# A change to a kernel

A Trainium2 kernel in raw Bass. Each change is traced through the code before it is run; then its result is given, and at the end why.

## The inputs

From the reference program:

~~~python
D_MODEL = 2048
BATCH = 1
SEQ = 256
DEPTH = 1
DEC_BATCH = 8
DEC_SEQ = 4
PAST_LEN = 256
PAGE_SIZE = 128
HEAD_DIM = 128
N_HEADS_TOTAL = D_MODEL // HEAD_DIM
N_HEADS_B = N_HEADS_TOTAL // 2
N_GROUPS_A = N_HEADS_TOTAL - N_HEADS_B
W_B = N_HEADS_B * HEAD_DIM
W_A = N_GROUPS_A * HEAD_DIM
D_MIX = W_A + W_B
CHUNK = 128
MOBA_BLOCK = 256
MOBA_TOPK = 3
MOBA_GATHER_ROWS = 64
NUM_BUCKETS = 32
MAX_DISTANCE = 1024
CONV_W = 3
D_FF = ((8 * D_MODEL // 3 + 127) // 128) * 128
ALPHA = (2 * DEPTH) ** 0.25
BETA = (8 * DEPTH) ** -0.25
LN_EPS = 1e-5
NEG_INF = -1e30
kernel_name = 'hymba_gmlp_moba_convffn_decoder_step'
_drawn_inputs = setup_inputs
def setup_inputs(seed: int = 0) -> dict:
    key = jax.random.key(seed)
    ks = jax.random.split(key, 32)
    f32 = jnp.float32
    n_pages = PAST_LEN // PAGE_SIZE
    n_used = DEC_BATCH * n_pages
    n_phys = n_used + max(1, n_used // 4)
    def nrm(k, shape, s):
        return jax.random.normal(k, shape, f32) * s
    page_table = jax.random.permutation(ks[0], n_phys)[:n_used].reshape(DEC_BATCH, n_pages).astype(jnp.int32)
    return {
        'x_prompt': nrm(ks[1], (BATCH, SEQ, D_MODEL), 1.0),
        'x_sample': nrm(ks[2], (DEC_BATCH, DEC_SEQ, D_MODEL), 1.0),
        'cache_k': nrm(ks[3], (DEPTH, n_phys, PAGE_SIZE, N_HEADS_B, HEAD_DIM), 1.0),
        'cache_v': nrm(ks[4], (DEPTH, n_phys, PAGE_SIZE, N_HEADS_B, HEAD_DIM), 1.0),
        'state_ffn_conv': nrm(ks[5], (DEPTH, DEC_BATCH, CONV_W - 1, 2 * D_FF), 1.0),
        'page_table': page_table,
        'c_prompt': nrm(ks[6], (BATCH, D_MODEL), 1.0),
        'c_sample': nrm(ks[7], (DEC_BATCH, D_MODEL), 1.0),
        'w_ada': nrm(ks[8], (DEPTH, D_MODEL, 6 * D_MODEL), 0.5 * D_MODEL ** -0.5),
        'b_ada': nrm(ks[9], (DEPTH, 6 * D_MODEL), 0.02),
        'w_in': nrm(ks[10], (DEPTH, D_MODEL, 3 * W_B + 2 * W_A), D_MODEL ** -0.5),
        'ln_sgu_g': 1.0 + nrm(ks[11], (DEPTH, W_A), 0.1),
        'ln_sgu_b': nrm(ks[12], (DEPTH, W_A), 0.02),
        'w_s': nrm(ks[13], (DEPTH, N_GROUPS_A, CHUNK, CHUNK), CHUNK ** -0.5),
        'b_s': 1.0 + nrm(ks[14], (DEPTH, N_GROUPS_A, CHUNK), 0.1),
        'rel_bias': nrm(ks[15], (NUM_BUCKETS, N_HEADS_B), 0.5),
        'norm_a_g': 1.0 + nrm(ks[16], (DEPTH, W_A), 0.1),
        'norm_b_g': 1.0 + nrm(ks[17], (DEPTH, W_B), 0.1),
        'w_out': nrm(ks[18], (DEPTH, D_MIX, D_MODEL), BETA * D_MIX ** -0.5),
        'ln1_g': 1.0 + nrm(ks[19], (DEPTH, D_MODEL), 0.1),
        'ln1_b': nrm(ks[20], (DEPTH, D_MODEL), 0.02),
        'w_up': nrm(ks[21], (DEPTH, D_MODEL, 2 * D_FF), D_MODEL ** -0.5),
        'w_conv': nrm(ks[22], (DEPTH, CONV_W, 2 * D_FF), CONV_W ** -0.5),
        'b_conv': nrm(ks[23], (DEPTH, 2 * D_FF), 0.02),
        'w_down': nrm(ks[24], (DEPTH, D_FF, D_MODEL), BETA * D_FF ** -0.5),
        'ln2_g': 1.0 + nrm(ks[25], (DEPTH, D_MODEL), 0.1),
        'ln2_b': nrm(ks[26], (DEPTH, D_MODEL), 0.02),
    }
def setup_inputs(seed=0):
    import zlib
    import numpy as np
    out = dict(_drawn_inputs(seed))
    spreads = {}
    factors = {'ln_sgu_b': 2.905,
     'b_s': 6.115,
     'norm_a_g': 5.522,
     'norm_b_g': 5.584,
     'ln1_b': 2.878,
     'b_conv': 8.0,
     'ln2_b': 2.907}
    for name, (base, spread) in spreads.items():
        noise = np.random.default_rng([zlib.crc32(name.encode()), seed]).standard_normal(out[name].shape)
        drawn = base * np.exp(spread * noise) if base else spread * noise
        out[name] = __import__('jax').numpy.asarray(drawn.astype(out[name].dtype))
    for name, factor in factors.items():
        out[name] = (out[name] * factor).astype(out[name].dtype)
    return out
~~~

## The kernel

This version passes the check below. Parts that the changes do not touch are left out, as marked.

~~~python
import math
from contextlib import ExitStack
import concourse.bass as bass
import numpy as np
from concourse import mybir
F32 = mybir.dt.float32
F32R = mybir.dt.float32r
I32 = mybir.dt.int32
ALU = mybir.AluOpType
ACT = mybir.ActivationFunctionType
AX = mybir.AxisListType
P = 128
D = 2048
SEQ = 256
NSEQ, TOK = 8, 4
SAMP = NSEQ * TOK
ROWS = SEQ + SAMP
HEADS = 8
PAST = 256
# ... lines 20 to 27 left out
SCALE = float(P) ** -0.5
# ... lines 29 to 34 left out
SLAB = 2 * 4 * P
# ... lines 36 to 70 left out
PARTS = {1: (1,), 2: (2, 3), 3: (4, 5), 5: (6, 7)}
# ... lines 72 to 80 left out
TURN_AT = {UNIT_END[q] + 1: q for q in UNIT_END}
# ... lines 82 to 85 left out
C_ID, C_TRI, C_M32, C_MP, C_MN, C_BD = 0, 128, 256, 512, 544, 576
C_ALL = 608
# ... lines 88 to 111 left out
class Steps:
    def __init__(self, eng, sem):
        self.eng, self.sem, self.n, self.it, self.per, self.start = eng, sem, 0, None, 0, 0
    def link(self, ins):
        self.n += 1
        ins.then_inc(self.sem, 1)
        self.eng.wait_ge(self.sem, self.n if self.it is None else self.it * self.per + self.n)
# ... lines 119 to 124 left out
def decoder_layer_program(nc, io, n_phys):
    with ExitStack() as ctx:
# ... lines 127 to 143 left out
        cst, _ = place("cst", [P, C_ALL])
        ones, _ = place("ones", [P, P])
# ... lines 146 to 159 left out
        proj, o_proj = place("proj", [P, 40 * ROWS])
# ... lines 161 to 172 left out
        RRa, _ = place("RRa", [P, SEQ], over=o_hl + 17408)
        RRd, _ = place("RRd", [P, SAMP], over=o_h + 4384)
# ... lines 175 to 182 left out
        SBi, _ = place("SBi", [P, 2 * ROWS], over=o_h)
        E4, _ = place("E4", [P, 2 * TOK], over=o_h + 2304)
        Qm, _ = place("Qm", [P, 2 * 256], over=o_h + 2336)
        Ls, _ = place("Ls", [P, 2 * ROWS], over=o_h + 4608)
        PTs, _ = place("PTs", [P, 4 * P], over=o_h + 6912)
        TB, _ = place("TB", [P, HEADS * 256], over=o_h + 9216)
        PN, _ = place("PN", [SAMP, 2 * P], over=o_h + 17408)
# ... lines 190 to 205 left out
        ps = ctx.enter_context(nc.psum_tensor("ps", [P, 8, 512], F32))
# ... lines 207 to 235 left out
        sq_part, sq_ready, m_ready, mH_ready, m_split = (
            sem("sq_part"), sem("sq_ready"), sem("m_ready"), sem("mH_ready"), sem("m_split"))
# ... lines 238 to 246 left out
        JOBS = {}
        def take(pe, job, bank, it=0, per=0):
            if taken[bank]:
                pe.wait_ge(bank_free[bank], taken[bank] + it * per)
            JOBS[job] = (bank, done[bank], taken[bank], per)
            taken[bank] += 1
            return ps[:, bank, :]
        def fill(ins, job):
            done[JOBS[job][0]] += 1
            ins.then_inc(bank_full[JOBS[job][0]], 1)
        def filled(eng, job, it=0):
            bank, n, _, per = JOBS[job]
            eng.wait_ge(bank_full[bank], n + 1 + it * per)
            return ps[:, bank, :]
        def release(ins, job):
            ins.then_inc(bank_free[JOBS[job][0]], 1)
        def released(eng, job, it=0):
            bank, _, n, per = JOBS[job]
            eng.wait_ge(bank_free[bank], n + 1 + it * per)
        def tile(t, k, lo=0, hi=ROWS):
            return t[:, k * ROWS + lo:k * ROWS + hi]
        def tiles(t, k, n, lo=0, hi=ROWS):
# ... lines 269 to 273 left out
        def spread(ap, *dims):
            return bass.AP(ap.tensor, ap.offset, [list(ap.ap[0])] + [list(d) for d in dims])
# ... lines 276 to 296 left out
        def in_done(eng, p):
            for t in range(4):
                released(eng, ("in", LAST, 4 * p + t))
        def root_at(a, lo):
            return (RRd[:, :] if lo else RRa[:, :]) if a == 0 else RRb[:, lo:SEQ if lo == 0 else ROWS]
        block = ctx.enter_context(nc.Block())
        @block.tensor
        def _(pe):
            def products(s, i, rhs_hi, rhs_lo, banks, first, last, ktiles=2, taking=None):
                pe.wait_ge(split_done, s + 1)
                n = len(banks)
                for t in range(n):
                    for kk in range(ktiles):
# ... lines 310 to 316 left out
                        mm = nc.tensor.matmul(out, wH[:, w:w + P], rhs_hi(kk), start=False, stop=stop)
                        if kk == ktiles - 1 and t == n - 1:
                            mm.then_inc(used, 1)
                        elif stop:
                            mm.then_inc(tile_done, 1)
            def ada_slab(slot, turn, k, copies, bank=6):
                if k == 0:
                    pe.wait_ge(adaS_ready, copies)
                pe.wait_ge(ada_in[slot], turn * 16 + 16)
                src = ada_slot(slot)
                for c in range(4):
                    mm = nc.tensor.matmul(ps[32 * c:32 * c + 32, bank, 0:256], cT[:, 32 * k:32 * k + 32],
                                          src[:, 256 * c:256 * (c + 1)], start=(k == 0), stop=(k == ADA_STEPS - 1))
                mm.then_inc(ada_used, 1)
            def ada_half_slab(slot, turn, j, copies, bank):
                if j == 0 and copies:
                    pe.wait_ge(adaS_ready, copies)
                pe.wait_ge(ada_in[slot], turn * 16 + 16)
                src = ada_slot(slot)
                for kk in range(2):
                    k = 2 * j + kk
                    for c in range(4):
                        mm = nc.tensor.matmul(ps[32 * c:32 * c + 32, bank, 0:P], cT[:, 32 * k:32 * k + 32],
                                              src[:, 512 * kk + P * c:512 * kk + P * (c + 1)], start=(k == 0), stop=(k == ADA_STEPS - 1))
                mm.then_inc(ada_used, 1)
            def ada_next(a):
# ... lines 343 to 345 left out
                if a == MOD_UNITS[2][0]:
                    released(pe, "bias")
                if a == MOD_UNITS[U_SC2][0]:
                    released(pe, "s PN")
# ... lines 350 to 356 left out
            def ada_turn(copies, job, it=0, per=0, blocks=2, bank=7):
                pe.wait_ge(adaS_ready, copies + 1)
                b = take(pe, job, bank, it, per)
                for j in range(blocks):
                    mm = nc.tensor.transpose(b[:, j * P:(j + 1) * P], adaS[:, j * P:(j + 1) * P], ident)
                fill(mm, job)
            def gate_rows(half):
                pe.wait_ge(ws_ready, 2)
                b = take(pe, ("ws", half), 7)
                fill(nc.tensor.matmul(b, ones[:, :], wsT[:, half * 512:(half + 1) * 512], start=True, stop=True), ("ws", half))
            def turn_va(r, hg, bank):
                pe.wait_ge(gelu_ready, hg + 1)
                job, n = ("va", r, hg), P if r < 2 else SAMP
                b = take(pe, job, bank)
                for h in range(4):
                    mm = nc.tensor.transpose(b[0:n, h * P:(h + 1) * P], tile(proj, 32 + 4 * hg + h, r * P, r * P + n), ident)
                fill(mm, job)
            def turn_v(r, hg, bank):
                in_done(pe, 4 + hg)
                job, n = ("v", r, hg), P if r < 2 else SAMP
                b = take(pe, job, bank)
                for h in range(4):
                    mm = nc.tensor.transpose(b[0:n, h * P:(h + 1) * P], tile(proj, 16 + 4 * hg + h, r * P, r * P + n), ident)
                fill(mm, job)
            def gates(c, gg, bank):
                pe.wait_ge(va_ready, c + 1)
                b = take(pe, ("gate", c, gg), bank)
                for g in range(4 * gg, 4 * gg + 4):
                    mm = nc.tensor.matmul(b[:, (g % 4) * P:(g % 4 + 1) * P], (VA0, VA1)[c][:, g * P:(g + 1) * P],
                                          wsT[:, g * P:(g + 1) * P], start=True, stop=True)
                fill(mm, ("gate", c, gg))
            def decode_gates(bank):
                pe.wait_ge(va_ready, 3)
                b = take(pe, "gate decode", bank)
                for g in range(HEADS):
                    mm = nc.tensor.matmul(b[:, g * SAMP:(g + 1) * SAMP], VAs[0:SAMP, g * P:(g + 1) * P],
                                          bd[0:SAMP, g * SAMP:(g + 1) * SAMP], start=True, stop=True)
                fill(mm, "gate decode")
            def sum_squares(job, bank, ready, parts, lo, hi):
                pe.wait_ge(sq_ready, ready)
                b = take(pe, job, bank)
# ... lines 398 to 403 stand in the diff
            pe.wait_ge(small_in, 16 * 2)
            ada_turn(0, ("turn", 0), blocks=1)
            for i, (c, g, half) in enumerate(IN_SLABS):
                k0, nk = CHUNKS[c]
                k = k0 + 2 * half
                if g == 0:
                    pe.wait_ge(h_ready, k // 2 + 1)
                banks = [(4 * g + t) % 5 for t in range(4)]
                products(i, i, lambda kk: tile(hH, (k + kk) % H_SLOTS), lambda kk: tile(hL, (k + kk) % H_SLOTS), banks, half == 0, half == nk // 2 - 1,
                         taking=lambda t: take(pe, ("in", c, 4 * g + t), banks[t]))
                bursts_after(i)
                if i == 2:
                    pe.wait_ge(bias_in, 32)
                    b = take(pe, "bias", 5)
                    fill(nc.tensor.matmul(b[0:HEADS, 0:REL_N], rbias[:, :], hot[:, :], start=True, stop=True), "bias")
# ... lines 419 to 434 left out
                if i == 72:
                    gates(0, 0, 5)
                    gates(0, 1, 7)
                if i == 74:
                    gates(1, 0, 6)
                if i == 75:
                    gates(1, 1, 5)
# ... lines 442 to 456 stand in the diff
                fill(nc.tensor.matmul(b[:, P:3 * P], q(P, 2 * P), k(0, 2 * P), start=True, stop=True), ("S", h))
            def past_scores(n):
                pe.wait_ge(kv_in[n % 2], 32 * (n // 2 + 1))
                pe.wait_ge(qm_ready, n + 1)
                for h in range(HEADS):
                    hh, hq = divmod(h, 4)
                    keys = KV[n % 2][:, :].rearrange("p (g h c) -> p g h c", g=PAGES, h=HEADS)[:, :, h, :]
                    mm = nc.tensor.matmul(ps[32 * hq:32 * hq + 32, 6 + hh, 0:PAST], Qm[:, (n % 2) * 256 + h * 32:(n % 2) * 256 + (h + 1) * 32],
# ... lines 465 to 471 stand in the diff
                                          tile(proj, 8 + h, SEQ, ROWS), start=True, stop=True)
                fill(mm, "S new")
            def turn_probabilities(h):
                pe.wait_ge(prob_ready, h + 1)
                b = take(pe, ("PT", h), 4)
                for j in range(3):
                    o = (h % 2) * 384 + j * P
                    mm = nc.tensor.transpose(b[:, j * P:(j + 1) * P], Pp[:, o:o + P], ident)
                fill(mm, ("PT", h))
            def attend(h):
                b = take(pe, ("PV", h), 5)
                released(pe, ("PT", h))
                o = (h % 2) * 384
                nc.tensor.matmul(b[:, 0:2 * P], Vrm[:, h * P:(h + 1) * P], PTp[:, o:o + 2 * P], start=True, stop=False)
                fill(nc.tensor.matmul(b[:, P:2 * P], Vrm[:, 1024 + h * P:1024 + (h + 1) * P], PTp[:, o + 2 * P:o + 3 * P],
                                      start=False, stop=True), ("PV", h))
            def out_slab(n):
                g, j = divmod(n, 2)
                pe.wait_ge(m_split, 4 * j + 4)
                products(S_OUT + n, n, lambda kk: mix_hi(4 * j + kk), lambda kk: mix_lo(4 * j + kk), OUT_BANKS, j == 0, j == 1, ktiles=4,
                         taking=lambda t: take(pe, ("out a", g, t), OUT_BANKS[t]))
            def past_values(n):
# ... lines 494 to 496 left out
                for kt in range(2):
                    for h in range(HEADS):
                        hh, hq = divmod(h, 4)
                        o = (n % 2) * 512 + ((2 * hh + kt) * 4 + hq) * 32
                        mm = nc.tensor.matmul(ps[32 * hq:32 * hq + 32, hh, 0:P], PTm[:, o:o + 32],
                                              KV[buf][:, kt * 1024 + h * P:kt * 1024 + (h + 1) * P],
                                              start=(n == 0 and kt == 0), stop=False)
# ... lines 504 to 512 stand in the diff
            new_scores()
            for h in range(1, HEADS):
                if h >= 2:
                    scores(h)
# ... lines 517 to 522 stand in the diff
            out_slab(7)
            turn_probabilities(HEADS - 1)
            attend(HEADS - 2)
            pe.wait_ge(s_prob, 1)
            b = take(pe, "s PT", 7)
            for hh in range(2):
                for kt in range(2):
                    mm = nc.tensor.transpose(b[:, (2 * hh + kt) * P:(2 * hh + kt + 1) * P], Ls[:, hh * ROWS + kt * P:hh * ROWS + (kt + 1) * P], ident)
            fill(mm, "s PT")
            b = take(pe, "s PN", 6)
            for hh in range(2):
                mm = nc.tensor.transpose(b[0:SAMP, hh * P:(hh + 1) * P], Ls[:, hh * ROWS + PAST:(hh + 1) * ROWS], ident)
            fill(mm, "s PN")
            out_slab(8)
            attend(HEADS - 1)
            take(pe, "O 0", 0)
            take(pe, "O 1", 1)
# ... lines 540 to 542 left out
            sum_squares("sum b", 4, 3, [tile(proj, k, 0, SEQ) for k in (8, 14, 15)], 0, SEQ)
# ... lines 544 to 554 left out
            released(pe, "s PN")
            for h in range(HEADS):
                hh, hq = divmod(h, 4)
                mm = nc.tensor.matmul(ps[32 * hq:32 * hq + 32, hh, 0:P], PN[0:SAMP, hh * P + 32 * hq:hh * P + 32 * hq + 32],
                                      Vn[0:SAMP, h * P:(h + 1) * P], start=False, stop=True)
                if h == 3:
                    fill(mm, "O 0")
            fill(mm, "O 1")
            out_slab(14)
            released(pe, "O 0")
            released(pe, "O 1")
            b = take(pe, "OT", 5)
            nc.tensor.transpose(b[:, 0:P], OS[:, 0:P], ident)
            fill(nc.tensor.transpose(b[:, P:2 * P], OS[:, P:2 * P], ident), "OT")
            out_slab(15)
            sum_squares("sum s", 4, 4, [RRb[:, SEQ:ROWS]], SEQ, ROWS)
            bursts_after(S_OUT + 15)
            def turn_rows(g, ln):
                pe.wait_ge(s4_ready, 4 * ln + g + 1)
                for r, bank in enumerate((4, 5, 7)):
                    n = P if r < 2 else SAMP
                    b = take(pe, ("rows", ln, g, r), bank)
                    for t in range(4):
                        mm = nc.tensor.transpose(b[0:n, t * P:(t + 1) * P], tile(S4, t, r * P, r * P + n), ident)
                    fill(mm, ("rows", ln, g, r))
            def spread_rows(ln):
                pe.wait_ge(ln_root, ln + 1)
                for j in range(2):
# ... lines 583 to 585 left out
                    for r in range(3):
                        n, at = P if r < 2 else SAMP, 142 + 3 * j + r
                        mm = nc.tensor.matmul(b[:, r * P:r * P + n], spread(small[0:n, at:at + 1], [0, P]), ident[0:n, 0:n], start=True, stop=True)
                    fill(mm, ("ln", ln, j))
            def turn_back():
                for r in range(3):
                    released(pe, ("rows", 1, 3, r))
                for t in range(4):
                    b = take(pe, ("back", t), (2, 3, 6, 4)[t])
                    for r in range(3):
                        n = P if r < 2 else SAMP
                        mm = nc.tensor.transpose(b[:, r * P:r * P + n], last_rows[r][:, t * P:(t + 1) * P], ident[0:n, 0:n])
# ... lines 598 to 675 left out
        def _(sp):
# ... lines 677 to 693 left out
            for i in range(-1, S_UP[0]):
# ... lines 695 to 697 left out
                if issued <= A_LATE < limit:
                    sp.wait_ge(kv_used, 2 * NSEQ)
# ... lines 700 to 743 left out
        def _(act):
            def eps_col(i):
                return small[:, 140 + i:141 + i]
            def hi(s, n4, slot, cols=SLAB):
# ... lines 748 to 751 left out
                nc.scalar.activation(wH[:, o:o + cols], raw[:, o:o + cols], ACT.Copy).then_inc(hi_done, 1)
# ... lines 753 to 755 left out
            def ada_copy(upto, bank=6, turn=None, cols=256):
# ... lines 757 to 759 left out
                nc.scalar.activation(adaS[:, 0:cols], ps[:, bank, 0:cols], ACT.Copy).then_inc(adaS_ready, 1)
# ... lines 761 to 763 left out
            def h_hi(p):
                act.wait_ge(h32_ready, p + 1)
                nc.scalar.activation(tiles(hH, 2 * p % H_SLOTS, 2), tiles(H32, p % 2 * 2, 2), ACT.Copy).then_inc(hH_ready, 1)
            def gelu(k, p):
                in_done(act, p)
                v = proj[:, k * ROWS:(k + 4) * ROWS]
# ... lines 770 to 772 left out
            def copy_va(r, hg):
                b = filled(act, ("va", r, hg))
                n = P if r < 2 else SAMP
                release(nc.scalar.activation(va_rows(r)[:, hg * 512:(hg + 1) * 512], b[0:n, :], ACT.Copy), ("va", r, hg))
            def scale_va(r):
                n = P if r < 2 else SAMP
                nc.scalar.activation(va_rows(r), va_rows(r), ACT.Identity, scale=small[0:n, 42 + r:43 + r],
                                     bias=small[0:n, 45 + r:46 + r]).then_inc(va_ready, 1)
            def copy_v(r, hg):
                b = filled(act, ("v", r, hg))
                dst = Vrm[:, r * 1024 + hg * 512:r * 1024 + (hg + 1) * 512] if r < 2 else Vn[0:SAMP, hg * 512:(hg + 1) * 512]
                release(nc.scalar.activation(dst, b if r < 2 else b[0:SAMP, :], ACT.Copy), ("v", r, hg))
            def square_a(lo, hi_col, ready):
                act.wait_ge(gm_ready, ready)
                return nc.scalar.activation(tiles(proj, 32, 8, lo, hi_col), tiles(proj, 24, 8, lo, hi_col), ACT.Square)
            def sgu_step(i):
# ... lines 789 to 805 left out
                if i == 70:
                    act.wait_ge(var_ready, 3)
                    nc.scalar.activation(small[:, 42:45], spread(small[:, 37:38], [2, 3]), ACT.Sqrt, bias=eps_col(0)).then_inc(va_sd, 1)
                if i == 71:
                    act.wait_ge(va_rs, 1)
                    scale_va(0)
                    scale_va(1)
                if i == 72:
                    scale_va(2)
                if i == 76:
# ... lines 816 to 831 stand in the diff
                act.wait_ge(logit_ready, h + 1)
                o = (h % 2) * 384
                nc.scalar.activation(Pp[:, o:o + P], Lp[:, o:o + P], ACT.Exp, bias=small[:, 50 + 2 * (h % 2):51 + 2 * (h % 2)],
                                     accum_out=small[:, 54 + 2 * (h % 2):55 + 2 * (h % 2)])
                nc.scalar.activation(Pp[:, o + P:o + 384], Lp[:, o + P:o + 384], ACT.Exp, bias=small[:, 51 + 2 * (h % 2):52 + 2 * (h % 2)],
                                     accum_out=small[:, 55 + 2 * (h % 2):56 + 2 * (h % 2)]).then_inc(exp_ready, 1)
            def copy_turned(g):
                b = filled(act, ("PT", g))
                o = (g % 2) * 384
                release(nc.scalar.activation(PTp[:, o:o + 384], b[:, 0:384], ACT.Copy), ("PT", g))
            def attended(g):
                b = filled(act, ("PV", g))
# ... lines 844 to 865 stand in the diff
                    exponentials(h)
                copy_turned(HEADS - 2)
                out_step(7)
                act.wait_ge(s_logit, 1)
                for hh in range(2):
                    e = nc.scalar.activation(Ls[:, hh * ROWS:(hh + 1) * ROWS], Ls[:, hh * ROWS:(hh + 1) * ROWS], ACT.Exp,
                                             bias=small[:, 58 + hh:59 + hh], accum_out=small[:, 60 + hh:61 + hh])
                e.then_inc(s_exp, 1)
                copy_turned(HEADS - 1)
                attended(HEADS - 2)
                b = filled(act, "s PT")
                release(nc.scalar.activation(PTs[:, :], b, ACT.Copy), "s PT")
# ... lines 878 to 881 left out
                root(1, "sum b", 0, SEQ)
# ... lines 883 to 886 left out
                for k in range(12, 16):
                    mix_hi_at(k)
                out_step(12)
                out_step(13)
                out_step(14)
                b = filled(act, "OT")
                rows = b[:, 0:256].rearrange("p (h c) -> p h c", h=8)
                nc.scalar.activation(tiles(proj, 8, 8, SEQ, ROWS), rows, ACT.Square).then_inc(sq_part, 1)
# ... lines 895 to 901 stand in the diff
            act.dma_start(xT[:, 0:4 * ROWS], io["xT"][:, 0:4 * ROWS]).then_inc(x_in, 16)
            act.wait_ge(c_in, 16)
            nc.scalar.activation(cT[:, :], cT[:, :], ACT.Silu).then_inc(c_silu, 1)
            unit_copy(0)
            hi(0, 0, 0)
            hi(1, 0, 1)
            h_hi(0)
            hi(2, 0, 2)
            for i in range(IN_N + 1):
# ... lines 911 to 913 left out
                if i < IN_GROUPS:
                    for t in range(4):
# ... lines 916 to 920 left out
                        release(nc.scalar.activation(tile(proj, k), ps[:, k % 5, 0:ROWS], ACT.Copy), ("in", 0, k))
                if i == 7:
                    act.dma_start(xT[:, 4 * ROWS:], io["xT"][:, 4 * ROWS:]).then_inc(x_rest_in, 16)
                for late in (1, 2):
                    parts = PARTS.get(TURN_AT.get(i - late), ())
                    if len(parts) >= late:
                        h_hi(parts[late - 1])
# ... lines 928 to 937 left out
            def copy_sum(g, ln):
                act.wait_ge(s4_ready, 4 * ln + g + 1)
                if ln:
                    for t in range(4):
                        k = 4 * g + t
                        y = nc.scalar.activation(tile(xT, k), tile(S4, t), ACT.Copy, scale=vec[:, V_G2 + k:V_G2 + k + 1])
                else:
                    y = nc.scalar.activation(tiles(xT, 4 * g, 4), tiles(S4, 0, 4), ACT.Copy)
                y.then_inc(s4_copied, 1)
            out_rest()
            def deviation(ln):
                act.wait_ge(ln_var, ln + 1)
                nc.scalar.activation(small[:, 130:133], spread(small[:, 135:136], [2, 3]), ACT.Sqrt, bias=eps_col(1)).then_inc(ln_sd, 1)
            copy_sum(3, 0)
            deviation(0)
            for c in range(8):
# ... lines 954 to 956 left out
                for t in range(1 if c == 0 else 2):
                    k = 2 * c + t
                    s, o = (SC2 + k) * MODS, (SH2 + k) * MODS
                    y = nc.scalar.activation(tile(H2, 2 * (c % 2) + t, 0, SEQ), tile(xT, k, 0, SEQ), ACT.Identity,
                                             scale=modT[:, s:s + 1], bias=modT[:, o:o + 1])
# ... lines 962 to 964 left out
                nc.scalar.activation(tiles(hH, 2 * c, 2), tiles(H2, 2 * (c % 2), 2), ACT.Copy).then_inc(h2H, 1)
# ... lines 966 to 969 left out
            def affine(c):
                for k in (2 * c, 2 * c + 1):
                    y = nc.scalar.activation(tile(xT, k), tile(xT, k), ACT.Identity, scale=vec[:, V_G1 + k:V_G1 + k + 1],
                                             bias=vec[:, V_B1 + k:V_B1 + k + 1])
# ... lines 974 to 988 left out
            def up_silu(G, gg, halves=2):
# ... lines 990 to 993 left out
                nc.scalar.activation(tiles(ffH, gg * 2, halves), tiles(Ff, 0, halves), ACT.Copy).then_inc(ffH_ready, 1)
# ... lines 995 to 1045 left out
            def scale_last(r):
                n, b = P if r < 2 else SAMP, filled(act, ("rows", 1, 3, r))
                release(nc.scalar.activation(last_rows[r][:, :], b[0:n, :], ACT.Identity, scale=small[0:n, 142 + r:143 + r],
                                             bias=small[0:n, 145 + r:146 + r]), ("rows", 1, 3, r))
# ... lines 1050 to 1052 left out
            for k in range(12):
                y = nc.scalar.activation(tile(WN, k), b[:, 0:ROWS], ACT.Identity, scale=vec[:, V_G2 + k:V_G2 + k + 1],
                                         bias=vec[:, V_B2 + k:V_B2 + k + 1])
# ... lines 1056 to 1059 left out
            for t in range(4):
                k, b = 12 + t, filled(act, ("back", t))
                y = nc.scalar.activation(tile(xT, k), b[:, 0:ROWS], ACT.Identity, scale=vec[:, V_G2 + k:V_G2 + k + 1],
                                         bias=vec[:, V_B2 + k:V_B2 + k + 1])
# ... lines 1064 to 1066 left out
        def _(dve):
            steps = Steps(dve, dve_step)
            vec_tt, vec_ts, vec_stt = nc.vector.tensor_tensor, nc.vector.tensor_scalar, nc.vector.scalar_tensor_tensor
            def lo(s, slot, cols=SLAB):
# ... lines 1071 to 1094 left out
            def modulate(p):
                slot, k = p % 2 * 2, 2 * p
                dp, dd = tiles(H32, slot, 2, 0, SEQ), by_seq(tiles(H32, slot, 2, SEQ, ROWS), 2)
                scale, shift = mods(16 + k, 2), mods(k, 2)
# ... lines 1099 to 1101 left out
                vec_tt(dd, dd, shift[1], ALU.add).then_inc(h32_ready, 1)
# ... lines 1103 to 1105 left out
            def mask_gates():
# ... lines 1107 to 1109 left out
                vec_tt(w, w, spread(cst[:, C_TRI:C_TRI + P], [0, HEADS], [1, P]), ALU.mult).then_inc(ws_ready, 1)
                w = bd[:, :].rearrange("p (g t) -> p g t", g=HEADS)
                vec_tt(w, w, spread(cst[0:SAMP, C_BD:C_BD + SAMP], [0, HEADS], [1, SAMP]), ALU.mult).then_inc(ws_ready, 1)
# ... lines 1113 to 1137 left out
            def gate_decode():
                b = filled(dve, "gate decode")
                for g in range(HEADS):
                    o = b[:, g * SAMP:(g + 1) * SAMP].rearrange("p (n t) -> p n t", t=TOK)
                    ins = vec_stt(o, o, vec[:, V_SG + g:V_SG + g + 1], spread(BS[:, g * P:g * P + 1], [0, NSEQ], [1, TOK]), ALU.mult, ALU.add)
                steps.link(ins)
                u = tiles(proj, 24, 8, SEQ, ROWS)
                release(vec_tt(u, u, b[:, 0:256].rearrange("p (g t) -> p g t", g=HEADS), ALU.mult), "gate decode")
                released(dve, "gate decode")
                dve.sem_inc(gm_ready, 1)
            def invert_root(a, job, lo_col):
                released(dve, job)
                rr = root_at(a, lo_col)
                steps.link(nc.vector.reciprocal(rr, rr))
            def norm_prompt(a, half):
                m = tiles(proj, (24, 0)[a] + 4 * half, 4, 0, SEQ)
                return vec_tt(m, m, spread(root_at(a, 0)[:, 0:1], [0, 4], [1, SEQ]), ALU.mult)
            def norm_samples(a):
                m = tiles(proj, (24, 0)[a], 8, SEQ, ROWS)
                return vec_tt(m, m, spread(root_at(a, SEQ)[:, 0:1], [0, 8], [1, SAMP]), ALU.mult)
            def sgu_step(i):
# ... lines 1159 to 1170 left out
                if i == 68:
                    steps.link(va_statistics(0, 1))
                    nc.vector.bn_aggr(small[:, 36:38], small[:, 0:12]).then_inc(var_ready, 1)
                if i == 69:
                    va_statistics(1, 1)
                    steps.link(va_statistics(2, 1))
                    nc.vector.bn_aggr(small[:, 38:40], small[:, 12:24]).then_inc(var_ready, 1)
                    nc.vector.bn_aggr(small[0:SAMP, 40:42], small[0:SAMP, 24:36]).then_inc(var_ready, 1)
                if i == 70:
                    dve.wait_ge(va_sd, 1)
                    steps.link(nc.vector.reciprocal(small[:, 42:45], small[:, 42:45]))
                    vec_stt(small[:, 45:48], spread(small[:, 36:37], [2, 3]), -1.0, small[:, 42:45], ALU.mult, ALU.mult).then_inc(va_rs, 1)
                if i == 73:
                    gate(0, 0)
                if i == 74:
                    gate(0, 1)
                if i == 75:
                    gate(1, 0)
                if i == 76:
                    gate(1, 1)
                if i == 77:
# ... lines 1192 to 1200 stand in the diff
            nc.vector.memset(ones[:, :], 1.0)
            nc.vector.memset(small[:, :], 1.0)
            steps.link(nc.vector.memset(cw[:, :], 0.0))
            nc.vector.memset(small[:, 140:141], EPS)
            nc.vector.memset(small[:, 141:142], EPS / ALPHA ** 2)
            dve.wait_ge(small_in, 16 * 2)
            for scale_at in (V_ADA + 16, V_ADA + SC2):
                ins = vec_ts(vec[:, scale_at:scale_at + 16], vec[:, scale_at:scale_at + 16], 1.0, None, ALU.add)
            steps.link(ins)
# ... lines 1210 to 1212 left out
            lo(0, 0)
            h_lo(0)
            lo(1, 1)
            lo(2, 2)
            for i in range(IN_N + 1):
                if i < IN_N:
                    c, g, half = IN_SLABS[i]
                    if c and half == CHUNKS[c][1] // 2 - 1:
                        for t in range(4):
# ... lines 1222 to 1227 left out
                            release(vec_tt(tile(proj, n), ps[:, k % 5, 0:ROWS], tile(proj, n), ALU.add), ("in", c, k))
                if i < IN_N:
                    lo(i + AHEAD, (i + AHEAD) % RING)
                for late in (1, 2):
                    parts = PARTS.get(TURN_AT.get(i - late), ())
                    if len(parts) >= late:
                        h_lo(parts[late - 1])
                    if late == 1 and len(parts) == 2:
                        modulate(parts[1])
# ... lines 1237 to 1244 left out
                if i == 4:
                    b = filled(dve, "bias")
                    nc.vector.tensor_copy(bvec[:, 0:REL_N], spread(b[0:HEADS, REL_N - 1:REL_N], [-1, REL_N]))
                    release(nc.vector.tensor_copy(bvec[:, REL_N:2 * REL_N], b[0:HEADS, 0:REL_N]), "bias")
                sgu_step(i)
            def own_queries(n):
# ... lines 1251 to 1253 left out
                vec_tt(q, tiles(proj, 0, 8, SEQ, ROWS), spread(cst[:, C_M32 + n * SAMP:C_M32 + n * SAMP + 1], [0, HEADS], [1, SAMP]),
# ... lines 1255 to 1259 left out
            def fold_norm(half):
                k = 8 * half
                shift, scale, temp = mods_from(SH2 + k), mods_from(SC2 + k), mods_from(k)
                steps.link(vec_tt(temp, scale, columns(V_B1 + k), ALU.mult))
                vec_tt(shift, shift, temp, ALU.add)
                steps.link(vec_tt(scale, scale, columns(V_G1 + k), ALU.mult))
            def mix_lo_at(k):
                dve.wait_ge(mH_ready, k + 1)
                w = width(k)
                vec_stt(mix_lo(k)[:, 0:w], mixed(k)[:, 0:w], vec[:, V_NA + k:V_NA + k + 1], mix_hi(k)[:, 0:w].bitcast(F32), ALU.mult,
                        ALU.subtract).then_inc(m_split, 1)
            def logits(h):
# ... lines 1272 to 1274 left out
                b = filled(dve, ("S", h))
                vec_stt(Lp[:, o:o + P], b[:, 0:P], SCALE, spread(TB[:, h * 256 + P - 1:h * 256 + P], [-1, P]), ALU.mult, ALU.add)
                release(vec_stt(Lp[:, o + P:o + 384], b[:, P:384], SCALE, spread(TB[:, h * 256 + 255:h * 256 + 256], [-1, 256]), ALU.mult, ALU.add), ("S", h))
                released(dve, ("S", h))
                nc.vector.tensor_reduce(small[:, m:m + 1], Lp[:, o:o + P], AX.X, ALU.max, negate=True)
                nc.vector.tensor_reduce(small[:, m + 1:m + 2], Lp[:, o + P:o + 384], AX.X, ALU.max, negate=True).then_inc(logit_ready, 1)
            def probabilities(h):
                o, m = (h % 2) * 384, 54 + 2 * (h % 2)
                dve.wait_ge(exp_ready, h + 1)
                steps.link(nc.vector.reciprocal(small[:, m:m + 2], small[:, m:m + 2]))
# ... lines 1285 to 1291 left out
            def out_step(n):
                lo(S_OUT + n + AHEAD, (n + AHEAD) % RING)
            def accumulate_out(g):
                for t, bank in enumerate(OUT_BANKS):
# ... lines 1296 to 1298 left out
                    vec_tt(by_seq(tiles(S4, t, 1, SEQ, ROWS), 1), by_seq(ps[:, bank:bank + 1, SEQ:ROWS], 1), mods(n, 1)[1], ALU.mult)
                    release(vec_stt(x, ps[:, bank, 0:SEQ], modT[:, n * MODS:n * MODS + 1], x, ALU.mult, ALU.add), ("out a", g, t))
                released(dve, ("out a", g, 1))
                x = tiles(xT, 2 * g, 2, SEQ, ROWS)
                steps.link(vec_tt(x, x, tiles(S4, 0, 2, SEQ, ROWS), ALU.add))
            for p in range(6, 10):
                in_done(dve, p)
            own_queries(0)
            invert_root(0, "sum ad", SEQ)
            norm_samples(0).then_inc(m_ready, 1)
            dve.wait_ge(table_in, TABLES * 16)
            logits(0)
# ... lines 1311 to 1316 stand in the diff
            own_queries(1)
            steps.link(vec_tt(sbn, sbn, spread(cst[:, C_MN:C_MN + 1], [0, 2], [TOK, NSEQ], [1, TOK]), ALU.add))
            b = filled(dve, "S new")
            release(vec_stt(spread(Ls[:, PAST:PAST + 1], [ROWS, 2], [1, SAMP]), spread(b[:, 0:1], [SAMP, 2], [1, SAMP]), SCALE,
                            spread(SBi[:, PAST:PAST + 1], [ROWS, 2], [1, SAMP]), ALU.mult, ALU.add), "S new")
            dve.wait_ge(vas_done, 2)
            def add_squares(k):
                dve.wait_ge(sq_part, k + 1)
                x = tile(proj, 8, 0, SEQ)
                return vec_tt(x, x, tile(proj, 8 + k, 0, SEQ), ALU.add)
            for h in range(1, HEADS):
                logits(h)
                probabilities(h - 1)
                if h == 1:
                    for k in range(4, 8):
                        mix_lo_at(k)
                if h >= 2:
                    own_queries(h)
                    out_step(h - 1)
                if h >= 4:
                    steps.link(add_squares(h - 3))
                if h % 2 == 0:
                    accumulate_out(h // 2 - 1)
            probabilities(HEADS - 1)
            add_squares(5).then_inc(sq_ready, 1)
            dve.wait_ge(kv_used, NSEQ)
            for hh in range(2):
                release(vec_stt(Ls[:, hh * ROWS:hh * ROWS + PAST], ps[:, 6 + hh, 0:PAST], SCALE, SBi[:, hh * ROWS:hh * ROWS + PAST],
                                ALU.mult, ALU.add), f"S past {hh}")
            released(dve, "S past 1")
            nc.vector.tensor_reduce(small[:, 58:60], Ls[:, :].rearrange("p (a c) -> p a c", a=2), AX.X, ALU.max, negate=True).then_inc(s_logit, 1)
            out_step(7)
            dve.wait_ge(s_exp, 1)
            steps.link(nc.vector.reciprocal(small[:, 60:62], small[:, 60:62]))
            for hh in range(2):
                ins = vec_ts(Ls[:, hh * ROWS:(hh + 1) * ROWS], Ls[:, hh * ROWS:(hh + 1) * ROWS], small[:, 60 + hh:61 + hh], None, ALU.mult)
# ... lines 1353 to 1355 left out
            b = filled(dve, "s PN")
            release(nc.vector.tensor_copy(PN[:, :], b[0:SAMP, 0:256]), "s PN")
            released(dve, "s PT")
            def own_probabilities(n):
                if n >= 2:
                    dve.wait_ge(kv_used, NSEQ + n - 1)
                vec_tt(PTm[:, (n % 2) * 512:(n % 2 + 1) * 512].rearrange("p (a c) -> p a c", a=16),
                       PTs[:, :].rearrange("p (a c) -> p a c", a=16),
                       spread(cst[:, C_M32 + n * SAMP:C_M32 + n * SAMP + 1], [0, 16], [1, SAMP]), ALU.mult).then_inc(ptm_ready, 1)
# ... lines 1365 to 1371 left out
            invert_root(1, "sum b", 0)
            norm_prompt(1, 0).then_inc(m_ready, 1)
            own_probabilities(4)
            norm_prompt(1, 1).then_inc(m_ready, 1)
# ... lines 1376 to 1388 left out
            for hh in range(2):
                b = filled(dve, f"O {hh}")
# ... lines 1391 to 1394 left out
            nc.vector.tensor_reduce(RRb[:, SEQ:ROWS], rows, AX.X, ALU.add).then_inc(sq_ready, 1)
# ... lines 1396 to 1399 left out
            vec_tt(m, m, spread(vec[:, V_NB:V_NB + 1], [1, 8], [0, SAMP]), ALU.mult).then_inc(m_ready, 1)
# ... lines 1401 to 1403 left out
            def residual(g, ln, job, gate_tile, td, s_last):
# ... lines 1405 to 1414 left out
                vec_tt(tiles(S4, 0, 4, SEQ, ROWS), tiles(S4, 0, 4, SEQ, ROWS), tiles(xT, 4 * g, 4, SEQ, ROWS), ALU.add).then_inc(s4_ready, 1)
# ... lines 1416 to 1423 left out
            def normalise(ln):
# ... lines 1425 to 1436 left out
                vec_stt(small[:, 145:148], spread(small[:, 134:135], [2, 3]), -1.0, small[:, 142:145], ALU.mult, ALU.mult).then_inc(mean_ready, 1)
# ... lines 1438 to 1442 left out
            def centred(c):
# ... lines 1444 to 1446 left out
                vec_tt(x, x, spread(b[:, 0:1], [0, 2], [1, ROWS]), ALU.add).then_inc(xn_ready, 1)
# ... lines 1448 to 1464 left out
            for c in range(8):
# ... lines 1466 to 1473 left out
                vec_tt(samples, samples, mods(SH2 + 2 * c, 2)[1], ALU.add).then_inc(h2_32, 1)
# ... lines 1475 to 1510 left out
            def accumulate(g, ph, td, s_last):
                S4d = tiles(S4, 0, 4, SEQ, ROWS)
                for t in range(4):
# ... lines 1514 to 1520 left out
                    if t == 0:
                        dve.wait_ge(dve_step, g + steps.n)
# ... lines 1523 to 1582 left out
            for c in range(6):
                dve.wait_ge(w_ready, c + 1)
                x = tiles(xT, 2 * c, 2)
                vec_tt(x, x, tiles(WN, 2 * c, 2), ALU.add).then_inc(y_ready, 1)
# ... lines 1587 to 1589 left out
        def _(pool):
            copy = nc.gpsimd.tensor_copy
            pool.sem_inc(tails_ready, 1)
            pool.dma_start(cst[:, 0:P], io["cst"][:, 0:P]).then_inc(small_in, 16)
# ... lines 1594 to 1598 left out
            pool.dma_start(cst[:, P:], io["cst"][:, P:]).then_inc(rest_in, 16)
# ... lines 1600 to 1632 left out
            pool.dma_start(io["kvT"][:, 8 * ROWS:], proj[:, 16 * ROWS:24 * ROWS]).then_inc(v_stored, 16)
            filled(pool, ("gate", 0, 0))
            filled(pool, ("gate", 0, 1))
            for hh in range(2):
                for t in range(TOK):
                    pool.dma_start(SBi[t:P:TOK, hh * ROWS:hh * ROWS + PAST],
                                   bass.AP(rows, HEADS * REL_N + 4 * hh * REL_N + TOK - 1 - t, [[REL_N, 4], [0, NSEQ], [1, PAST]])).then_inc(table_in, 16)
                    pool.dma_start(E4[t:P:TOK, hh * TOK:(hh + 1) * TOK],
                                   bass.AP(rows, HEADS * REL_N + 4 * hh * REL_N + REL_MAX - t, [[REL_N, 4], [0, NSEQ], [1, TOK]])).then_inc(table_in, 16)
# ... lines 1642 to 1646 left out
            pool.dma_start(io["kvT"][:, 0:8 * ROWS], proj[:, 8 * ROWS:16 * ROWS]).then_inc(k_stored, 16)
# ... lines 1648 to 1650 left out
            nc.gpsimd.tensor_tensor(VAs[:, :], VAs[:, :], SH[:, :], ALU.add).then_inc(vas_done, 1)
# ... lines 1652 to 1693 left out
def kernel(**inputs):
# ... lines 1695 to 1739 left out
    cst, hot = shape_constants()
# ... lines 1741 to 1774 left out
~~~

## The check

Each version is built for the chip and then run in the instruction-level simulator with its race detector on. The run must end, and the outputs must be finite and agree with the reference within bounds. A version can fail by a data race, a semaphore race, a deadlock, NaN or inf, wrong values, a read of memory that it has not written, or a refusal by the build. The simulator fills memory that was never written with NaN and refuses most reads of bytes that still belong to an earlier tile. The race detector takes semaphore waits and drains, with what follows from them, as order. Queue order serves between TensorE's matmuls and transposes, except in the row-tile case below; on another engine it does not order a compute instruction's write after an earlier compute instruction's read, whatever the distance. It also counts as data races, when nothing orders them, two engines on one PSUM bank and 32-partition quadrant, reads included; two matmuls from different row tiles of one tiling mode into one bank and quadrant; and two Pool instructions in which different Q7 cores both read or both write the same 16 partitions, the cores being counted from each operand's start partition. A wait on an engine's compute instruction covers its earlier compute instructions. Most reads of SBUF or PSUM bytes last written under another tensor's name are refused, padding included.

## Change 1, to the kernel above

~~~diff
--- before.py
+++ after.py
@@ -398,6 +398,17 @@
                 for k, part in enumerate(parts):
                     mm = nc.tensor.matmul(b[:, lo:hi], ones[:, :], part, start=(k == 0), stop=(k == len(parts) - 1))
                 fill(mm, job)
+            def quarter_sums(job, bank, ready, lo, hi):
+                pe.wait_ge(sq_ready, ready)
+                b = take(pe, job, bank)
+                for j in range(2):
+                    for c in range(4):
+                        mm = nc.tensor.matmul(b[32 * c:32 * c + 32, lo:hi], ones[:, 0:32], tile(proj, 32 + 4 * j + c, lo, hi), start=(j == 0), stop=(j == 1))
+                fill(mm, job)
+            def joined_sums(job, parts_job, bank, parts, lo, hi):
+                released(pe, parts_job)
+                b = take(pe, job, bank)
+                fill(nc.tensor.matmul(b[:, lo:hi], ones[:, :], parts, start=True, stop=True), job)
             pe.wait_ge(c_silu, 1)
             for a in range(HALF):
                 ada_next(a)
@@ -442,15 +453,18 @@
                 if i == 76:
                     decode_gates(7)
                 if i == 77:
-                    sum_squares("sum a", 5, 1, [tile(proj, k, 0, SEQ) for k in range(32, 40)], 0, SEQ)
-            turn_v(0, 0, 0)
-            turn_v(1, 0, 6)
-            turn_v(2, 0, 7)
-            sum_squares("sum ad", 5, 2, [tile(proj, k, SEQ, ROWS) for k in range(32, 40)], SEQ, ROWS)
+                    quarter_sums("quarters a", 5, 1, 0, SEQ)
+                if i == 78:
+                    joined_sums("sum a", "quarters a", 6, RRa[:, :], 0, SEQ)
+                    quarter_sums("quarters ad", 5, 2, SEQ, ROWS)
+            joined_sums("sum ad", "quarters ad", 7, RRd[:, :], SEQ, ROWS)
+            turn_v(0, 0, 2)
+            turn_v(1, 0, 3)
+            turn_v(2, 0, 4)
             def scores(h):
                 if h == 0:
-                    for p in range(6, 10):
-                        in_done(pe, p)
+                    in_done(pe, 6)
+                    in_done(pe, 8)
                 b = take(pe, ("S", h), h % 2)
                 q, k = lambda lo, hi: tile(proj, h, lo, hi), lambda lo, hi: tile(proj, 8 + h, lo, hi)
                 nc.tensor.matmul(b[:, 0:P], q(0, P), k(0, P), start=True, stop=True)
@@ -465,7 +479,9 @@
                                           keys, start=(n == 0), stop=(n == NSEQ - 1))
                 mm.then_inc(kv_used, 1)
             def new_scores():
-                b = take(pe, "S new", 3)
+                in_done(pe, 7)
+                in_done(pe, 9)
+                b = take(pe, "S new", 5)
                 for h in range(HEADS):
                     hh, hq = divmod(h, 4)
                     mm = nc.tensor.matmul(b[32 * hq:32 * hq + 32, hh * SAMP:(hh + 1) * SAMP], tile(proj, h, SEQ, ROWS),
@@ -504,9 +520,6 @@
                 mm.then_inc(kv_used, 1)
             scores(0)
             scores(1)
-            turn_v(0, 1, 2)
-            turn_v(1, 1, 5)
-            turn_v(2, 1, 4)
             take(pe, "S past 0", 6)
             take(pe, "S past 1", 7)
             past_scores(0)
@@ -517,6 +530,8 @@
                     attend(h - 2)
                     past_scores(h - 1)
                 out_slab(h - 1)
+                if h <= 3:
+                    turn_v(h - 1, 1, 5)
                 if h == HEADS - 1:
                     past_scores(h)
                 turn_probabilities(h - 1)
@@ -816,16 +831,20 @@
                     square_a(0, P, 1)
                 if i == 77:
                     square_a(P, 2 * P, 2).then_inc(sq_ready, 1)
-                if i == 79:
+                if i == 78:
+                    b = filled(act, "quarters a")
+                    release(nc.scalar.activation(RRa[:, :], b[:, 0:SEQ], ACT.Copy), "quarters a")
                     square_a(SEQ, ROWS, 3).then_inc(sq_ready, 1)
-                    root(0, "sum a", 0, SEQ)
+                    root(0, "sum a", 0, SEQ, 1.0 / 32)
+                    b = filled(act, "quarters ad")
+                    release(nc.scalar.activation(RRd[:, :], b[:, SEQ:ROWS], ACT.Copy), "quarters ad")
             def out_step(n):
                 hi_ahead(S_OUT, S_OUT // 4, n)
-            def root(a, job, lo, hi_col):
+            def root(a, job, lo, hi_col, copies=1.0):
                 b = filled(act, job)
-                release(nc.scalar.activation(root_at(a, lo), b[:, lo:hi_col], ACT.Sqrt, scale=1.0 / 1024, bias=eps_col(0)), job)
+                release(nc.scalar.activation(root_at(a, lo), b[:, lo:hi_col], ACT.Sqrt, scale=copies / 1024, bias=eps_col(0)), job)
             def mix_hi_at(k):
-                act.wait_ge(m_ready, 1 if k < 8 else k // 4)
+                act.wait_ge(m_ready, 1 + k // 4)
                 w = width(k)
                 nc.scalar.activation(mix_hi(k)[:, 0:w], mixed(k)[:, 0:w], ACT.Copy, scale=vec[:, V_NA + k:V_NA + k + 1]).then_inc(mH_ready, 1)
             def exponentials(h):
@@ -844,22 +863,21 @@
                 nc.scalar.activation(tile(proj, 8 + g, 0, SEQ), b[:, 0:SEQ], ACT.Square).then_inc(sq_part, 1)
                 release(nc.scalar.activation(tile(proj, g, 0, SEQ), b[:, 0:SEQ], ACT.Copy), ("PV", g))
             def attention():
+                root(0, "sum ad", SEQ, ROWS, 1.0 / 32)
                 copy_v(0, 0)
                 copy_v(1, 0)
                 copy_v(2, 0)
-                root(0, "sum ad", SEQ, ROWS)
                 act.wait_ge(v_stored, 16)
                 for k in range(4):
                     mix_hi_at(k)
-                copy_v(0, 1)
-                copy_v(1, 1)
-                copy_v(2, 1)
                 exponentials(0)
                 for k in range(4, 8):
                     mix_hi_at(k)
                 act.wait_ge(k_stored, 16)
                 for h in range(1, HEADS):
                     if h >= 2:
+                        if h <= 4:
+                            copy_v(h - 2, 1)
                         copy_turned(h - 2)
                         out_step(h - 1)
                         attended(h - 2)
@@ -895,7 +913,7 @@
                 release(nc.scalar.activation(tiles(proj, 0, 8, SEQ, ROWS), rows, ACT.Copy), "OT")
                 out_step(15)
                 root(1, "sum s", SEQ, ROWS)
-                act.wait_ge(m_ready, 4)
+                act.wait_ge(m_ready, 5)
                 nc.scalar.activation(tiles(mix, 8, 8, SEQ, ROWS), tiles(proj, 0, 8, SEQ, ROWS), ACT.Copy).then_inc(mH_ready, 1)
                 out_step(16)
             act.dma_start(cT[:, :], io["cT"][:, :]).then_inc(c_in, 16)
@@ -1192,9 +1210,7 @@
                     gate_decode()
                 if i == 78:
                     invert_root(0, "sum a", 0)
-                if i == 79:
                     norm_prompt(0, 0)
-                    norm_prompt(0, 1)
             for bank in range(5):
                 dve.sem_inc(bank_free[bank], 1)
             dve.sem_inc(conv_ready, 2)
@@ -1311,6 +1327,7 @@
             for k in range(4):
                 mix_lo_at(k)
             lo(S_OUT + AHEAD, AHEAD)
+            norm_prompt(0, 1).then_inc(m_ready, 1)
             sbn = spread(SBi[:, PAST:PAST + 1], [ROWS, 2], [TOK, NSEQ], [1, TOK])
             steps.link(vec_tt(sbn, spread(E4[:, 0:1], [TOK, 2], [0, NSEQ], [1, TOK]),
                               spread(cst[:, C_MP:C_MP + 1], [0, 2], [TOK, NSEQ], [1, TOK]), ALU.mult))
~~~

### Trace

1. Hunks in diff order.
 - PE gains `quarter_sums` (four column tiles of 32 rows, tiles `32 + 4 * j + c`) and `joined_sums`.
 - At `i == 77` and `i == 78` the sums become quarters in bank 5 and "sum a" in bank 6; after the loop come "sum ad" in bank 7 and `turn_v(0..2, 0)` in banks 2, 3, 4.
 - `scores(0)` waits for groups 6 and 8; `new_scores` waits for 7 and 9 and takes bank 5 instead of 3.
 - `turn_v(·, 1)` leaves the place after `scores(1)` and enters the h loop at h = 1, 2, 3, in bank 5.
 - Act's step 78 copies quarters to `RRa` and `RRd`; `root` gains a factor 1/32; `mix_hi_at` waits `1 + k // 4`.
 - `copy_v(·, 1)` moves from before `exponentials(0)` into the loop at h = 2, 3, 4. The last `m_ready` wait becomes 5.
 - DVE: `norm_prompt(0, 0)` runs at 78; `norm_prompt(0, 1)` follows `mix_lo_at(3)` and increments `m_ready`.

2. Quarter arithmetic. Block c holds the column sums of tiles 32+c and 36+c, replicated on 32 rows. `ones[:, :]` times the copy then yields 32 times the total, and `copies / 1024` with 1/32 undoes this. `start=(j == 0)` is per quadrant: the Trainium skill's PSUM page says the written-bits are cleared per bank and 32-partition quadrant, so four open groups in one bank do not harm one another. All four use the whole K = 128, hence different column tiles and not row tiles. Values are right.

3. `RRa` has two Act writes: the copy, then `root` after "sum a" is filled. PE reads `RRa` for "sum a" between them, and `b = filled(act, job)` orders the second write after that read. DVE's reciprocal waits for the release of "sum a". `RRd` takes 128 bytes from o_h+4384, between the end of `Qm` (2336 + 2048 = 4384) and `Ls` at 4608. Both are wholly written before the read, under their own names.

4. Could step 78 deadlock? PE after slab 78: released "quarters a" (Act 78), joins, then needs `sq_ready` 2. Act 78: copy, `square_a(SEQ, ROWS, 3)`, increment to 2, `root` after "sum a", then "quarters ad". `gm_ready` 3 comes from DVE 77. Bank 5's earlier job is `gates(1, 1, 5)`, bank 6's is `gates(1, 0, 6)`; DVE releases them at 76 and 75. Each wait has an earlier producer.

5. Count `m_ready`: `norm_samples(0)` 1, `norm_prompt(0, 1)` 2, `norm_prompt(1, 0)` 3, `norm_prompt(1, 1)` 4, samples 5. Waits: k 0..3 → 1 (with `norm_prompt(0, 0)` earlier on DVE), 4..7 → 2, 8..11 → 3, 12..15 → 4, last → 5. All agree.

6. Bank 5 chain: "quarters ad", "S new", v(0,1), PV 0, v(1,1), PV 1, v(2,1), PV 2. Act's order is copy_v(0,1), copy_turned(0), attended(0), copy_v(1,1), copy_turned(1), attended(1), copy_v(2,1). PE at h = 2: attend(0) needs copy_v(0,1), and turn_v(1,1) needs attended(0). No cycle. `Vrm` heads 4..7 are first read by attend(4), long after attend(1) waited for copy_v(1,1).

7. Banks 2, 3 and 4: the last input group releases them, `turn_v(·, 0)` fills them, and `copy_v(·, 0)` releases them before `out_slab(0)` and PT 0 take them. Closed by `pe.wait_ge(bank_free[bank], ...)` in `take`.

8. What do the moved `turn_v(·, 1)` read, and who rewrites those bytes? They read `tile(proj, 16 + 4 * hg + h, ...)` with hg = 1, so `proj` tiles 20..23. Before `mix_hi_at(0)` Act has `act.wait_ge(v_stored, 16)`. The DMA behind that semaphore reads `proj[:, 16 * ROWS:24 * ROWS]`, tiles 16..23. A wait for a store to finish reading, just before other writes, likely guards an overwrite. Act's next writes are the `mix_hi` tiles, with `Pp` between them. The squares over `proj` 8..15 have their own wait, `k_stored`. So the mix tiles of k = 0..7, hi or through `mH_ready` lo, lie over the v tiles. The placement of `mix` is left out; this is an inference from the wait. The old order fits it: copy_v(·, 0), mix 0..3, copy_v(·, 1), mix 4..7, each half of v turned before the matching half was overwritten.

9. With that overlay, the removed order matters. Formerly Act itself ran `copy_v(0..2, 1)`, each waiting for a filled bank, before `mix_hi_at(4)`; PE's reads were thus finished. Now `mix_hi_at(4..7)` precedes Act's loop and waits only for `m_ready` 2, which DVE posts without hearing of any `turn_v(·, 1)`. PE reaches `turn_v(0, 1, 5)` at h = 1 after `out_slab(0)`, which waits for `m_split` 4 only: mix 0..3. Nothing orders PE's read of tiles 20..23 with Act's write of mix 4..7.

10. Is it harmless if mix uses another part? At h = 2, `out_slab(1)` waits for `m_split` 8, so both hi and lo of 4..7 are complete before `turn_v(1, 1, 5)` reads. Whichever of the two lies on tiles 20..23, v is gone by then. If only tiles 16..19 were shared, no harm would follow; the printed lines cannot exclude that.

11. Remaining: `in_done` 6 and 8 for heads 0..3, with 7 and 9 before head 4 is scored. The map of groups to heads is left out, but the split fits q in 6, 7 and k in 8, 9. DVE's "S new" release precedes its loop, so bank 5 does not stall.

12. Weighing: sums, counts and bank chains hold. The fault is the lost order between transposing v's second half and overwriting it with mix 4..7. The first unordered pair is `turn_v(0, 1, 5)` against `mix_hi_at(4..7)` or its lo part; the later ordered overwritten reads would come after. A data race is forecast, with the unseen placement of `mix` as the main doubt.

Verdict before the run: it fails with a data race (chance of passing: 33 in 100).

### Result

The version failed with a data race.

~~~text
RaceCondition: Single-core race (core 0)
READ(proj_69) without proper synchronization with prior op WRITE(mix_73) which is Activation instruction #175, but this READ is only synchronized with Activation instructions through #172.
Prior Instruction I-9308 : ACT Activation wait:S[m_ready]>=2 out=[dt.float32r@mix_73_set+5760:[[9216, 128], [1, 288]]] in=[dt.float32@proj_69_set+8064:[[11520, 128], [1, 288]], 0, dt.float32@vec_53_set+132:[[536, 128], [1, 1]], 0] func=ActivationFunctionType.Copy  update:S[mH_ready]++1
Current Instruction I-3194 :  PE Matmult wait:S[bank_free5]>=9 out=[dt.float32@ps_set+2560:[[4096, 128], [1, 128]]] in=[dt.float32@cst_54_set:[[608, 128], [1, 128]], dt.float32@proj_69_set+5760:[[11520, 128], [1, 128]]] start_tensor_calc=True stop_tensor_calc=True is_transpose=True tile_size=(128, 128) tile_position=(0, 0) 
~~~

## Trying a fix

Step 9 found this fault. I-9308, Act's #175, is `mix_hi_at(4)`, writing at `mix` +5760 with `m_ready` 2; I-3194 is `turn_v(0, 1, 5)`, reading `proj` tile 20 at +5760. All three turns must be copied before `mix_hi_at(4)`, which `out_slab(1)` needs.

~~~diff
--- before.py
+++ after.py
@@ -521,4 +521,7 @@
             scores(0)
             scores(1)
+            turn_v(0, 1, 2)
+            turn_v(1, 1, 3)
+            turn_v(2, 1, 4)
             take(pe, "S past 0", 6)
             take(pe, "S past 1", 7)
@@ -531,6 +534,4 @@
                     past_scores(h - 1)
                 out_slab(h - 1)
-                if h <= 3:
-                    turn_v(h - 1, 1, 5)
                 if h == HEADS - 1:
                     past_scores(h)
@@ -871,4 +872,7 @@
                 for k in range(4):
                     mix_hi_at(k)
+                copy_v(0, 1)
+                copy_v(1, 1)
+                copy_v(2, 1)
                 exponentials(0)
                 for k in range(4, 8):
@@ -877,6 +881,4 @@
                 for h in range(1, HEADS):
                     if h >= 2:
-                        if h <= 4:
-                            copy_v(h - 2, 1)
                         copy_turned(h - 2)
                         out_step(h - 1)
~~~

Act waits for each filled bank in `copy_v(·, 1)` before `mix_hi_at(4)`, so the reads of v come first. Banks 2, 3 and 4 are free after `copy_v(·, 0)`, which depends on no later turn, so no cycle arises; bank 5 passes from "S new" to PV 0. The main risks are hidden: the later read of `RRa` by `norm_prompt(0, 1)`, the unseen overlays, and the map behind `in_done` 6 and 8. These leave a pass likely, not certain. Chance of passing: 77 in 100.

The patched version passed the check.

The run confirms that the patch cures the race and shows no second fault; no chip ran the patched version. The patch gives up the part of the change that spread the turns and copies of v's second half over the h loop. The quarter sums, bank 5 for "S new" and the later `norm_prompt(0, 1)` stay. The try's "All three turns must be copied before `mix_hi_at(4)`" asks too much: only the turns' reads must be finished, which waits for the filled banks already give. Copies before `exponentials(0)` are more order than mix 4 asks for; copies after it were not run.

## Why change 1 failed

Engines meet only through semaphores, by the code and the Trainium skill's overview, so an overwrite must wait for the other engine's read. Before the change Act's own `copy_v(·, 1)`, each behind a `filled` wait, protected the turns. On a chip this race could do harm; besides, `turn_v(1, 1, 5)` follows `out_slab(1)`'s wait for `m_split` 8, so it reads v already overwritten (not run).

The trace in hindsight. The forecast was right. Steps 8 and 9 decided it: the `v_stored` wait suggested that mix lies on v, and PE's wait for `m_split` 4 leaves mix 4 unordered. One overbroad claim: step 9, "Nothing orders PE's read of tiles 20..23 with Act's write of mix 4..7". That holds for `turn_v(0, 1, 5)` only; the turns at h = 2 and 3 come after `m_split` 8, as step 10 says. Step 8 guessed the left-out placement of `mix`, and the message settles it for tile 20; step 10's doubt about sharing only tiles 16..19 falls. Step 7 rests on `OUT_BANKS`, left out. The patched version lacks step 10's overwritten reads, since its three copies precede mix 4..7.

To carry over. When a copy that waits for another engine's result is moved later on its queue, check which writes on that queue it used to precede, and whether they land on bytes the other engine still reads. A wait for a store of a region, just before other writes, hints that the region is about to be reused.
